# A change to a kernel

A Trainium2 kernel in raw Bass. Each change is traced through the code before it is run; then its result is given, and at the end why.

## The inputs

From the reference program:

~~~python
D_MODEL = 1024
BATCH = 1
SEQ = 256
DEPTH = 2
CTX_LEN = 256
GRID_W = 64
HEAD_DIM = 64
ATTN_WIDTH = D_MODEL // 2
SGU_WIDTH = D_MODEL // 4
FOURIER_WIDTH = D_MODEL // 4
MIX_WIDTH = ATTN_WIDTH + SGU_WIDTH + FOURIER_WIDTH
N_Q_HEADS = ATTN_WIDTH // HEAD_DIM
N_KV_HEADS = N_Q_HEADS // 4
KV_WIDTH = N_KV_HEADS * HEAD_DIM
SGU_HEAD_DIM = 64
N_SGU_HEADS = SGU_WIDTH // SGU_HEAD_DIM
FOURIER_GROUP_DIM = 64
N_FOURIER_GROUPS = FOURIER_WIDTH // FOURIER_GROUP_DIM
IN_WIDTH = ATTN_WIDTH + 2 * KV_WIDTH + 2 * SGU_WIDTH + FOURIER_WIDTH
Q_END = ATTN_WIDTH
K_END = Q_END + KV_WIDTH
V_END = K_END + KV_WIDTH
U_END = V_END + SGU_WIDTH
G_END = U_END + SGU_WIDTH
WINDOW = 128
BLOCK = 128
CHUNK = 128
D_FF = 4 * D_MODEL
ROPE_THETA = 10000.0
EPS = 1e-6
NEG_INF = -1e30
DEPTH_2 = 1
PLE_DIM = 256
LRU_WIDTH = D_MODEL
LRU_BLOCKS = 8
LRU_BLOCK = LRU_WIDTH // LRU_BLOCKS
CONV_WIDTH = 4
LRU_C = 8.0
LRU_A_MIN = 0.9
LRU_A_MAX = 0.999
GLA_HEADS = 4
GLA_RANK = 16
GLA_TAU = 16.0
def setup_inputs(seed=0):
    out = dict(first_inputs(seed))
    for name, value in second_inputs(seed + 1).items():
        if name != "x":
            out[name + "_2"] = value
    return out
def setup_inputs(seed=0):
    import zlib
    import numpy as np
    out = dict(_drawn_inputs(seed))
    spreads = {}
    factors = {'sink': 8.0,
     'b_sgu': 7.235,
     'g_sgu': 36.945,
     'ln2_g_2': 8.696,
     'ln2_b_2': 8.138,
     'w_ple_gate_2': 23.648,
     'b_ple_gate_2': 200.0,
     'p_2': 5.972,
     'w_ple_2': 5.931}
    for name, (base, spread) in spreads.items():
        noise = np.random.default_rng([zlib.crc32(name.encode()), seed]).standard_normal(out[name].shape)
        drawn = base * np.exp(spread * noise) if base else spread * noise
        out[name] = __import__('jax').numpy.asarray(drawn.astype(out[name].dtype))
    for name, factor in factors.items():
        out[name] = (out[name] * factor).astype(out[name].dtype)
    return out
~~~

## The kernel

This version passes the check below. Parts that the changes do not touch are left out, as marked.

~~~python
import math
from contextlib import ExitStack
import numpy as np
import concourse.bass as bass
from concourse import mybir
from concourse.alu_op_type import AluOpType as ALU
F32 = mybir.dt.float32
ACT = mybir.ActivationFunctionType
AX = mybir.AxisListType
NEXP = 32
RING = 6
CW = 4096
def smalls(depth=2):
    one = [("cc", 16), ("ident", 128), ("ropec", 256), ("ropes", 256), ("rot", 128),
           ("bd", 256), ("dftc", 512), ("dfts", 512), ("band", 512)]
    for l in range(depth):
        one += [(f"b_ada{l}", 48), (f"g_pre_mix{l}", 8), (f"g_mix{l}", 8), (f"g_post_mix{l}", 8),
                (f"g_pre_ff{l}", 8), (f"g_post_ff{l}", 8), (f"sink{l}", 16), (f"b_sgu{l}", 256),
                (f"g_sgu{l}", 256), (f"w_sgu{l}", 512)]
    two = [("lev", 1024), ("conv_w", 32), ("conv_b", 8), ("lru_b_r", 8), ("lru_b_i", 8), ("lam", 8),
           ("gla_b", 4), ("gla_g", 2), ("ln1_g", 8), ("ln1_b", 8), ("ln2_g", 8), ("ln2_b", 8),
           ("b_ple", 8), ("b_router", 32), ("b_up", 512), ("w_router", 256), ("w_glr", 128),
# ... lines 23 to 32 left out
    def __init__(self, name, sem, depth=None):
        self.name = name
        self.sem, self.n, self.items, self.seen, self.depth = sem, 0, [], {}, depth
    def wait(self, *toks):
        for t in toks:
            if t is None:
                continue
            if isinstance(t, list):
                self.wait(*t)
                continue
            s, v = t
            if self.seen.get(s.name, 0) < v:
                self.seen[s.name] = v
                self.items.append(lambda e, s=s, v=v: e.wait_ge(s, v))
    def do(self, fn, *toks):
        self.wait(*toks)
        if self.depth and self.n >= self.depth:
            self.wait((self.sem, self.n + 1 - self.depth))
        self.n += 1
        sem = self.sem
        self.items.append(lambda e: fn(e).then_inc(sem, 1))
        return (self.sem, self.n)
    def quiet(self, fn, *toks):
        self.wait(*toks)
        self.items.append(fn)
    def run(self, e):
        self.regs = [e.alloc_register(f"{self.name}_f{i}") for i in range(NEXP)]
        self.over = e.alloc_register(f"{self.name}_over")
        self.emit(e, self.items)
    def emit(self, e, items):
        for i in items:
            if isinstance(i, tuple):
                reg, zero, other = i
                with e.If_cmp(self.over if reg is None else self.regs[reg], 0, "IS_EQ"):
                    self.emit(e, zero)
                with e.Else():
                    self.emit(e, other)
            else:
                i(e)
class Counter:
    def __init__(self, sem):
        self.sem, self.n = sem, 0
def build(nc, A, out):
    (T1, W1), (T2, W2) = smalls()
    ctx = ExitStack()
    with ctx:
        def sb(name, w, p=128):
            return ctx.enter_context(nc.sbuf_tensor(name, [p, w], F32))
        def sem(name):
            return ctx.enter_context(nc.semaphore(name))
        SM1 = sb("SM1", max(W1, W2 + 0))
        XS_ = sb("XS", 4096)
        HN_ = sb("HN", 4096)
        CAT_ = sb("CAT", 4096)
        BIG = sb("BIG", 16384)
        RG = sb("RG", 3 * CW)
        STAT = sb("STAT", 512 * 3)
        MISC = sb("MISC", 1100)
        HOLD = sb("HOLD", 1024)
        SILK = SM1[:, W1:W1 + 256]
        MODT = sb("MODT", 96 * 2 + 16 * 6)
        BD = sb("BDN", 1024, 32)
        PS = ctx.enter_context(nc.psum_tensor("PS", [128, 4096], F32))
# ... lines 96 to 105 left out
        FLAG = ctx.enter_context(nc.sbuf_tensor("FLAG", [1, 40], mybir.dt.int32))
        s_out = sem("s_out")
        def view(t, off, *dims):
            w = int(np.prod(dims))
            a = t[:, off:off + w]
            if len(dims) == 2:
                a = a.rearrange("p (a b) -> p a b", a=dims[0])
            elif len(dims) == 3:
                a = a.rearrange("p (a b c) -> p a b c", a=dims[0], b=dims[1])
            return a
        def s1(n, *dims):
            o, w = T1[n]
            return view(SM1, o, *(dims or (w,)))
        def s2(n, *dims):
            o, w = T2[n]
            return view(SM1, o, *(dims or (w,)))
        def mm(bank_ap, pairs, *waits, start=True, stop=True, last=None, check=True):
            n = len(pairs)
            tok = None
            pe.wait(*waits)
            for i, (l, r) in enumerate(pairs):
                st, sp_ = start and i == 0, stop and i == n - 1
                def f(e, l=l, r=r, st=st, sp_=sp_):
                    return e.matmul(bank_ap, l, r, start=st, stop=sp_, skip_group_check=not check)
                if i < n - 1:
                    pe.quiet(f)
                elif last is not None:
                    last.n += 1
                    pe.quiet(lambda e, f=f: f(e).then_inc(last.sem, 1))
                    tok = (last.sem, last.n)
                else:
                    tok = pe.do(f)
            return tok
        free = [None] * 8
# ... lines 140 to 142 left out
        def take():
            while True:
                b = pool[turn[0] % len(pool)]
                turn[0] += 1
                if b not in opened or free[b] is not wait_of[b]:
                    opened.add(b)
                    wait_of[b] = free[b] = ("open", free[b])
                    return b
        def takes(n):
            while True:
                b = pool[turn[0] % len(pool)]
                if b % n == 0 and all(x not in opened or free[x] is not wait_of[x] for x in range(b, b + n)):
                    return [take() for _ in range(n)]
                turn[0] += 1
        wait_of = [None] * 8
        def fr(b):
            return free[b][1] if isinstance(free[b], tuple) and free[b][0] == "open" else free[b]
        slot_cnt = [0] * RING
        slot_rel = [(0, None)] * 3 + [(1 << 30, None)] * 3
        held = set()
        def ring(s):
            if s < 3:
                return RG[:, s * CW:(s + 1) * CW]
            return BIG[:, (s - 3) * CW:(s - 2) * CW]
        def load_chunk(src, wide=False, extra=(), at=None):
            s = min((x for x in range(RING if wide else 3) if x not in held), key=lambda x: slot_rel[x][0])
            n, tok = slot_rel[s]
            if n == 1 << 30:
                sp.wait(*extra)
            sp.wait(tok)
            slot_cnt[s] += 16
            sp.quiet(lambda e: e.dma_start(ring(s), src).then_inc(s_slot[s], 16))
            if at is None:
                held.add(s)
            else:
                slot_rel[s] = (at, (rel.sem, at))
            return s, (s_slot[s], slot_cnt[s])
        class Last:
            def __init__(self, tk):
                self.s = [x.name for x in s_slot].index(tk[0].name)
                self.sem = rel.sem
            @property
            def n(self):
                return rel.n
            @n.setter
            def n(self, v):
                rel.n = v
                held.discard(self.s)
                slot_rel[self.s] = (v, (rel.sem, v))
        sp.quiet(lambda e: e.dma_start(SM1[:, 0:144], A["sm1"][:, 0:144]).then_inc(s_cc, 16))
        act.quiet(lambda e: e.dma_start(XS_[:, :], A["xs"]).then_inc(s_in, 16))
        t_sm, t_in = (s_sm, 16), (s_in, 16)
        XS = XS_[:, :].rearrange("p (k t) -> p k t", k=8)
        HN = HN_[:, :].rearrange("p (k t) -> p k t", k=8)
        CAT = CAT_[:, :].rearrange("p (k t) -> p k t", k=8)
        ones = MISC[:, 0:128]
        epsb = MISC[:, 128:129]
        o512, o256 = MISC[:, 130:258], MISC[:, 258:386]
        onet = MISC[:, 386:642]
        MX, DN, ES, NM, RD = (MISC[:, 642 + 4 * i:646 + 4 * i] for i in range(5))
        SV = MISC[:, 662:1100]
        t_c = []
        t_c.append(dve.do(lambda e: e.memset(ones, 1.0 / 1024)))
        t_c.append(dve.do(lambda e: e.memset(o512, 1.0 / 512)))
        t_c.append(dve.do(lambda e: e.memset(o256, 1.0 / 256)))
        t_c.append(dve.do(lambda e: e.memset(onet, 1.0)))
        t_const = t_c[-1]
        SILP = HOLD[:, 0:256].rearrange("p (k s) -> p k s", s=32)
        ROW = view(SM1, W1 + 256, 2, 512)
        t = dve.do(lambda e: e.memset(HOLD[:, 0:256], 0.0))
        t_sil = act.do(lambda e: e.activation(SILP[:, :, 0:2], s1("cc", 8, 2), ACT.Silu), (s_cc, 16), t)
        t_sil = act.do(lambda e: e.activation(SILK, HOLD[:, 0:256], ACT.Copy), t_sil)
        row_free = [None, None]
        n_ada = [0]
        def mod(l):
            return MODT[:, 96 * l:96 * l + 96].rearrange("p (j s) -> p j s", s=2)
        def ada(l, c):
            s, tk = load_chunk(A[f"w_ada{l}"][c])
            w = ring(s).rearrange("p (k n) -> p k n", k=8)
            b = take()
            pe.wait(t_sil, tk, fr(b))
            for k in range(8):
                g = k % 4
                f = (lambda e, k=k, g=g, b=b, w=w: e.matmul(banks[b][32 * g:32 * g + 32, :],
                                                            SILK[:, 32 * k:32 * k + 32],
                                                            w[:, k, :], start=k < 4, stop=k >= 4))
                if k < 7:
                    pe.quiet(f)
                else:
                    Last(tk).n += 1
                    pe.quiet(lambda e, f=f: f(e).then_inc(rel.sem, 1))
            q = n_ada[0] % 2
            n_ada[0] += 1
            t = act.do(lambda e: e.activation(ROW[:, q, :], banks[b][:, :], ACT.Copy), (rel.sem, rel.n), row_free[q])
            free[b] = t
            yield 3
            b2 = take()
            pe.wait(t, fr(b2))
            for j in range(4):
                f = lambda e, j=j: e.transpose(banks[b2][:, 128 * j:128 * j + 128], ROW[:, q, 128 * j:128 * j + 128], s1("ident"))
                tok = pe.do(f) if j == 3 else pe.quiet(f)
            row_free[q] = tok
            yield 0
            dst = mod(l)[:, 4 * c:4 * c + 4, :]
            bias = s1(f"b_ada{l}")[:, 4 * c:4 * c + 4].rearrange("p (j o) -> p j o", o=1).broadcast_to([128, 4, 2])
            part = banks[b2][:, :].rearrange("p (j g s) -> p j g s", j=4, g=4)
            sums = MODT[:, 192:200].rearrange("p (j s) -> p j s", s=2)
            dve.wait(t_sm)
            t = dve.do(lambda e: e.tensor_reduce(sums, part[:, :, :, 0:2].rearrange("p j g s -> p j s g"), AX.X, ALU.add), tok)
            free[b2] = t
            return dve.do(lambda e: e.tensor_tensor(dst, sums, bias, ALU.add), t)
        def coef(l, i):
            o = W1 + 1280 + 64 * l + 16 * i
            return SM1[:, o:o + 16].rearrange("p (k s) -> p k s", s=2)
        def gain(l, i, part, g, plus, tok):
            gv = s1(f"{g}{l}").rearrange("p (k o) -> p k o", o=1).broadcast_to([128, 8, 2])
            m = mod(l)[:, 8 * part:8 * part + 8, :]
            return dve.do(lambda e: e.scalar_tensor_tensor(coef(l, i), m, plus, gv, ALU.add, ALU.mult), tok)
        def rstd(bank, T, slot, tok, eps, s=0):
            r = STAT[:, 768 * s + 256 * slot:768 * s + 256 * slot + T]
            me = HOLD[:, 256 * s:256 * s + T]
            tm = HOLD[:, 512 + 256 * s:512 + 256 * s + T]
            ps = banks[bank][:, 0:T]
            a = dve.do(lambda e: e.tensor_scalar(me, ps, eps, None, ALU.add), tok)
            free[bank] = a
            b = act.do(lambda e: e.activation(r, me, ACT.Sqrt), a)
            yield 1
            c = dve.do(lambda e: e.reciprocal(r, r), b)
            d = dve.do(lambda e: e.tensor_tensor(tm, r, r, ALU.mult), c)
            d = dve.do(lambda e: e.scalar_tensor_tensor(tm, tm, -0.5, me, ALU.mult, ALU.mult), d)
            d = dve.do(lambda e: e.scalar_tensor_tensor(r, tm, 1.5, r, ALU.add, ALU.mult), d)
            return r, d
        def meansq(src, dst, ks, T, w, toks, dst_free=None):
            b = take()
            ts = []
            for i, k in enumerate(ks):
                ts.append(act.do(lambda e, k=k: e.activation(dst[:, k, 0:T], src[:, k, 0:T], ACT.Square),
                                 toks[i], dst_free))
            for i, k in enumerate(ks):
                if i % 4 == 0:
                    yield 2
                tok = mm(banks[b][:, 0:T], [(w, dst[:, k, 0:T])], ts[i], fr(b), t_const,
                         start=i == 0, stop=i == len(ks) - 1)
            return b, tok
        class Mean:
            def __init__(self, src, dst, n, w):
                self.src, self.dst, self.n, self.w, self.i, self.due, self.b = src, dst, n, w, 0, None, None
            def add(self, k, tok):
                t = act.do(lambda e: e.activation(self.dst[:, k, :], self.src[:, k, :], ACT.Square), tok)
                self.flush()
                self.due = (k, t)
            def flush(self):
                if self.due is None:
                    return
                if self.b is None:
                    self.b = take()
                k, t = self.due
                self.tok = mm(banks[self.b][:, 0:256], [(self.w, self.dst[:, k, :])], t, fr(self.b), t_const,
                              start=self.i == 0, stop=self.i == self.n - 1)
                self.i += 1
                self.due = None
            def close(self):
                self.flush()
                return self.b, self.tok
        def finish(g):
            while True:
                try:
                    next(g)
                except StopIteration as e:
                    return e.value
        def own(t, s):
            return t[:, :, 256 * s:256 * s + 256]
        def prenorm(l, s, toks, ca, part_sh, tok_c, hn_free, eps=1e-6):
            X, N = own(XS, s), own(HN, s)
            b, tk = yield from meansq(X, N, range(8), 256, ones, toks, hn_free)
            r, tr = yield from rstd(b, 256, 0, tk, eps, s)
            m = mod(l)
            outt = []
            for k in range(8):
                a = dve.do(lambda e, k=k: e.scalar_tensor_tensor(
                    N[:, k, :], X[:, k, :], coef(l, ca)[:, k, s:s + 1], r, ALU.mult, ALU.mult), tr, tk, tok_c)
                outt.append(act.do(lambda e, k=k: e.activation(
                    N[:, k, :], N[:, k, :], ACT.Identity, bias=m[:, 8 * part_sh + k, s:s + 1]), a, tok_c))
            return outt
        def post(l, s, Y, mean, cg, tok_c):
            X = own(XS, s)
            b, tk = mean.close()
            r, tr = yield from rstd(b, 256, 0, tk, 1e-6, s)
            outt = []
            for k in range(8):
                a = dve.do(lambda e, k=k: e.scalar_tensor_tensor(
                    Y[:, k, :], Y[:, k, :], coef(l, cg)[:, k, s:s + 1], r, ALU.mult, ALU.mult), tr, tok_c)
                outt.append(dve.do(lambda e, k=k: e.tensor_tensor(X[:, k, :], X[:, k, :], Y[:, k, :], ALU.add), a))
            return outt, tk
        FFH = view(BIG, 0, 32, 256)
        Q = view(BIG, 8192, 4, 256)
        KZ = view(BIG, 9216, 2, 512)
        V = view(BIG, 10240, 4, 128)
        PT = view(BIG, 10752, 2, 2, 512)
        YM = view(BIG, 10752, 8, 256)
        U = view(BIG, 12800, 2, 256)
        GV = view(BIG, 13312, 2, 256)
        FT = view(BIG, 13824, 2, 256)
        GF = view(BIG, 14336, 2, 2, 256)
        P = view(BIG, 12800, 2, 2, 512)
        TMPA = view(BIG, 15360, 256)
        KR = view(BIG, 15616, 256)
        TMPB = view(BIG, 15872, 512)
        def linear(w, cols, src, T, toks, tk, emit, last_rel):
            for n, c in enumerate(cols):
                b = take()
                tok = mm(banks[b][:, 0:T], [(w[:, k, c:c + 128], src[:, k, 0:T]) for k in range(8)],
                         tk, toks, fr(b), last=Last(tk) if last_rel and n == len(cols) - 1 else None)
                free[b] = emit(n, banks[b][:, 0:T], tok)
        def linears(*a):
            w, cols, src, T, toks, tk, emit, last_rel = a
            for n, c in enumerate(cols):
                linear(w, [c], src, T, toks, tk, lambda _, ps, tok, n=n: emit(n, ps, tok), last_rel and n == len(cols) - 1)
                yield 3.5
        def copy_to(dst, ps, tok, *w):
            return act.do(lambda e: e.activation(dst, ps, ACT.Copy), tok, *w)
        def wchunk(name, c, k=8):
            s, tk = load_chunk(A[name][c])
            return ring(s).rearrange("p (k n) -> p k n", k=k), tk
# ... lines 367 to 372 left out
        def keys_values(l, s, w, tk, hn, rel_last):
            N = own(HN, s)
            ks = slice(256 * s, 256 * s + 256)
            def e_k(n, ps, tok):
                if s == 0:
                    return copy_to(KR, ps, tok, mixed["k"])
                copy_to(KZ[0:64, 0, ks], ps[0:64, :], tok, mixed["kv"], t_kz)
                return copy_to(KZ[64:128, 1, ks], ps[64:128, :], tok)
# ... lines 381 to 405 left out
        def until(*what):
            while what not in done:
                yield 1
        def mix(l, s):
            while (l, 3) not in ada_t:
                yield 1
            N, C = own(HN, s), own(CAT, s)
# ... lines 413 to 420 left out
            def e_q(n, ps, tok):
                t = copy_to(Q[:, n, :], ps, tok, mixed["q"])
                tq.append(t)
                return t
# ... lines 425 to 428 left out
            def e_u(n, ps, tok):
                t = act.do(lambda e: e.activation(U[:, n, :], ps, ACT.Gelu_apprx_tanh), tok, mixed["p"])
                tu.append(t)
                return t
# ... lines 433 to 445 left out
            def e_f(n, ps, tok):
                t = copy_to(FT[:, n, :], ps, tok, mixed["p"])
                tf.append(t)
                return t
# ... lines 450 to 463 left out
            t = dve.do(lambda e: e.tensor_scalar(SV[:, 16:24], SV[:, 0:8], 1.0 / 64, 1e-6, ALU.mult, ALU.add), t)
            t = act.do(lambda e: e.activation(SV[:, 32:40], SV[:, 16:24], ACT.Sqrt), t)
            t = dve.do(lambda e: e.reciprocal(SV[:, 48:56], SV[:, 32:40]), t)
            rb = SV[:, 48:56].rearrange("p (a o) -> p a o", o=1).broadcast_to([128, 8, 64])
# ... lines 468 to 522 left out
            def scores(j, qb):
                bb = takes(2)
                for hf in range(2):
                    tok = mm(banks[bb[hf]][:, 0:wd],
                             [(Q[:, j, qb * 128:qb * 128 + 128], KZ[:, hf, 512 - wd:512])],
                             tq[j], kvt[0][0], kvt[-1][0], fr(bb[hf]))
                return bb, tok
            def small(i):
                par = i % 2
                return [x_[:, 2 * par:2 * par + 2] for x_ in (MX, DN, ES, NM, RD)]
            def soft_a(i, j, qb, bb, tok):
# ... lines 534 to 546 left out
                for hf in range(2):
                    t = act.do(lambda e, hf=hf: e.activation(P[:, par, hf, 0:wd], both[:, hf, 0:wd], ACT.Exp,
                                                            bias=mx[:, hf:hf + 1], scale=0.125,
                                                            accum_out=dn[:, hf:hf + 1]), tn, pr_[par])
                    free[bb[hf]] = t
                    ex.append(t)
                ex.append(act.do(lambda e: e.activation(es, nm, ACT.Exp), td))
                return ex
            def soft_b(i, ex):
                par = i % 2
                mx, dn, es, nm, rd = small(i)
                t = dve.do(lambda e: e.tensor_tensor(rd, dn, es, ALU.add), *ex)
                t = dve.do(lambda e: e.reciprocal(rd, rd), t)
                return [dve.do(lambda e, hf=hf: e.tensor_scalar(P[:, par, hf, 0:wd], P[:, par, hf, 0:wd], rd[:, hf:hf + 1], None, ALU.mult), t)
                        for hf in range(2)]
# ... lines 562 to 625 left out
                def e_y(n, ps, tok, c=c):
                    t = copy_to(YM[:, 4 * c + n, :], ps, tok)
                    mean.add(4 * c + n, t)
                    return t
# ... lines 630 to 642 left out
        def ff(l, s):
            N, C = own(HN, s), own(CAT, s)
# ... lines 645 to 651 left out
                def e_h(n, ps, tok, c=c):
                    k = 4 * c + n
                    a = act.do(lambda e: e.activation(FFH[:, k, :], ps, ACT.Relu), tok, ffh_free[0])
                    h_t.append(act.do(lambda e: e.activation(FFH[:, k, :], FFH[:, k, :], ACT.Square), a))
                    return a
# ... lines 657 to 671 left out
        def kv1():
            yield from until("attention", 0, 0)
            while (1, 3) not in ada_t:
                yield 1
            if (1, 0) not in gains:
                gains[1, 0] = gain(1, 0, 1, "g_pre_mix", 1.0, ada_t[1, 3])
            hn = yield from prenorm(1, 1, xt[1], 0, 0, gains[1, 0], None)
            yield 10
            w, tk = wchunk("w_in1", 1)
            yield from keys_values(1, 1, w, tk, hn, True)
        def adas(l, cs, dt=6):
            for c in cs:
                ada_t[l, c] = yield from ada(l, c)
                yield dt
        def chain(*gs):
            for g in gs:
                yield from g
        def together(*gs):
            clocks = [[0.0, i, g] for i, g in enumerate(gs)]
            while clocks:
                clocks.sort(key=lambda c: c[:2])
                try:
                    clocks[0][0] += next(clocks[0][2])
                except StopIteration:
                    clocks.pop(0)
        def after(g, wait):
            yield wait
            yield from g
# ... lines 700 to 719 left out
        T = 256
        XAP = view(BIG, 0, 8, 260)
        XA = view(BIG, 2080, 8, 256)
        R = view(BIG, 4128, 8, 256)
        S_ = view(BIG, 6176, 8, 256)
        I_ = view(BIG, 8224, 8, 256)
# ... lines 726 to 728 left out
        LG = view(BIG, 14368, 4, 256)
        GLR = view(BIG, 15392, 256)
        ET = HN_[:, 0:2048].rearrange("p (l t) -> p l t", l=8)
        KE = HN_[:, 2048:4096].rearrange("p (l t) -> p l t", l=8)
        QE = CAT_[:, 0:2048].rearrange("p (l t) -> p l t", l=8)
        YB = CAT_[:, 2048:4096].rearrange("p (k t) -> p k t", k=8)
        ACC = view(BIG, 0, 8, 256)
        H = XS[:, :, 0:256]
        SIDE = XS[:, :, 256:512]
        hsrc = x_toks
        def lin2(name, c, emit, T=256, src=XS, toks=None):
            s, tk = load_chunk(A[name][c])
            w = ring(s).rearrange("p (k n) -> p k n", k=8)
            linear(w, [0, 128, 256, 384], src, T, hsrc if toks is None else toks, tk, emit, True)
# ... lines 743 to 746 left out
            def e_xa(n, ps, tok, c=c):
                k = 4 * c + n
                t = act.do(lambda e: e.activation(XAP[:, k, 3:259], ps, ACT.Copy), tok, t_big_free)
                a = dve.do(lambda e: e.tensor_scalar(XA[:, k, :], XAP[:, k, 0:256], cw[:, k, 0:1], cb[:, k:k + 1],
                                                    ALU.mult, ALU.add), t, tz, t_s2)
                for i in range(1, 4):
                    a = dve.do(lambda e, i=i: e.scalar_tensor_tensor(XA[:, k, :], XAP[:, k, i:i + 256], cw[:, k, i:i + 1],
                                                                    XA[:, k, :], ALU.mult, ALU.add), a)
                txa[k] = a
                return t
# ... lines 757 to 759 left out
        YA = S_
        def lin2g(name, c, emit):
            s, tk = load_chunk(A[name][c])
            w = ring(s).rearrange("p (k n) -> p k n", k=8)
            yield from linears(w, [0, 128, 256, 384], XS, 256, hsrc, tk, emit, True)
        def qkv():
            def e_q2(n, ps, tok):
                tq2[n] = act.do(lambda e: e.activation(Q2[:, n, :], ps, ACT.Copy, scale=128.0 ** -0.5), tok)
                return tq2[n]
            yield from lin2g("w_in_2", 4, e_q2)
            def e_k2(n, ps, tok):
                tk2[n] = act.do(lambda e: e.activation(K2[:, n, :], ps, ACT.Copy), tok)
                return tk2[n]
# ... lines 773 to 784 left out
        def lru():
# ... lines 786 to 788 left out
            for k in range(8):
                b = take()
                tok = mm(banks[b][:, 0:256], [(wr_[:, k, :], XA[:, k, :])], txa[k], fr(b), t_s2)
                t = act.do(lambda e, k=k, b=b: e.activation(R[:, k, :], banks[b][:, 0:256], ACT.Sigmoid, bias=br_[:, k:k + 1]), tok, t_s2)
                free[b] = t
                tr_.append(t)
                b = take()
                tok = mm(banks[b][:, 0:256], [(wi_[:, k, :], XA[:, k, :])], fr(b))
                t = act.do(lambda e, k=k, b=b: e.activation(I_[:, k, :], banks[b][:, 0:256], ACT.Sigmoid, bias=bi_[:, k:k + 1]), tok)
                free[b] = t
                ti_.append(t)
# ... lines 800 to 802 left out
            t = act.do(lambda e: e.activation(c0, lam, ACT.Abs), t_s2)
            t = act.do(lambda e: e.activation(c0, c0, ACT.Exp, scale=-1.0), t)
            t = dve.do(lambda e: e.tensor_scalar(c1, c0, 2.0, None, ALU.add), t)
            t = dve.do(lambda e: e.reciprocal(c1, c1), t)
# ... lines 807 to 818 left out
            for k in range(8):
                ts_.append(act.do(lambda e, k=k: e.activation(S_[:, k, :], R[:, k, :], ACT.Tanh, scale=c4[:, k:k + 1]), t_cl, tr_[k]))
            ta_ = []
            for k in range(8):
                ta_.append(act.do(lambda e, k=k: e.activation(R[:, k, :], R[:, k, :], ACT.Exp, scale=c3[:, k:k + 1]), ts_[k]))
            yield 4
            tsq = []
            for k in range(8):
                t = dve.do(lambda e, k=k: e.tensor_scalar(XAP[:, k, 0:256], S_[:, k, :], 1.0, None, ALU.add), ts_[k], txa[k])
                t = dve.do(lambda e, k=k: e.reciprocal(XAP[:, k, 0:256], XAP[:, k, 0:256]), t)
                t = dve.do(lambda e, k=k: e.scalar_tensor_tensor(S_[:, k, :], S_[:, k, :], 2.0, XAP[:, k, 0:256], ALU.mult, ALU.mult), t)
                tsq.append(act.do(lambda e, k=k: e.activation(S_[:, k, :], S_[:, k, :], ACT.Sqrt), t))
            for k in range(8):
                t = dve.do(lambda e, k=k: e.tensor_tensor(I_[:, k, :], I_[:, k, :], XA[:, k, :], ALU.mult), ti_[k])
                t = dve.do(lambda e, k=k: e.tensor_tensor(I_[:, k, :], I_[:, k, :], S_[:, k, :], ALU.mult), t, tsq[k])
                ya_t.append(dve.do(lambda e, k=k: e.tensor_tensor_scan(S_[:, k, :], R[:, k, :], I_[:, k, :], 0.0, ALU.mult, ALU.add), t, ta_[k]))
        def log_gates():
# ... lines 836 to 842 left out
            yield 2
            G4 = ET.rearrange("p l t -> p (l t)")[:, 0:1024].rearrange("p (h t) -> p h t", h=4)
            A4 = ET.rearrange("p l t -> p (l t)")[:, 1024:2048].rearrange("p (h t) -> p h t", h=4)
            tab, tz_ = [], []
            tgl = t
# ... lines 848 to 853 left out
            t = act.do(lambda e: e.activation(A4, G4, ACT.Abs), *tz_)
            t = act.do(lambda e: e.activation(A4, A4, ACT.Exp, scale=-1.0), t)
            t = act.do(lambda e: e.activation(A4, A4, ACT.Ln, bias=1.0), t)
            t = dve.do(lambda e: e.scalar_tensor_tensor(G4, G4, 0.0, A4, ALU.min, ALU.subtract), t)
            t = dve.do(lambda e: e.tensor_scalar(G4, G4, 1.0 / 16, None, ALU.mult), t)
            for h in range(4):
                tlg.append(dve.do(lambda e, h=h: e.tensor_tensor_scan(LG[:, h, :], onet, G4[:, h, :], 0.0, ALU.mult, ALU.add), t))
        GA = SIDE
        def gate(c0_, fn, put):
            for c in range(2):
                def em(n, ps, tok, c=c):
                    return put(4 * c + n, ps, tok)
                yield from lin2g("w_in_2", c0_ + c, em)
        def put_ga(k, ps, tok):
            a = act.do(lambda e: e.activation(GA[:, k, :], ps, ACT.Gelu_apprx_tanh), tok)
            tya[k] = dve.do(lambda e: e.tensor_tensor(YA[:, k, :], YA[:, k, :], GA[:, k, :], ALU.mult), a, ya_t[k])
            return a
        def put_ma(k, ps, tok):
            a = act.do(lambda e: e.activation(XAP[:, k, 0:256], ps, ACT.Sigmoid), tok, ya_t[k])
            tya[k] = dve.do(lambda e: e.tensor_tensor(YA[:, k, :], YA[:, k, :], XAP[:, k, 0:256], ALU.mult), a, tya[k])
            return a
        GB = GA
        def put_go(k, ps, tok):
            tgo[k] = act.do(lambda e: e.activation(GB[:, k, :], ps, ACT.Silu), tok, tya[k])
            return tgo[k]
        def put_mb(k, ps, tok):
            a = act.do(lambda e: e.activation(XAP[:, k, 0:256], ps, ACT.Sigmoid), tok, tya[k])
            tgo[k] = dve.do(lambda e: e.tensor_tensor(GB[:, k, :], GB[:, k, :], XAP[:, k, 0:256], ALU.mult), a, tgo[k])
            return a
        def gla():
            lev = s2("lev", 8, 128)
            gg = s2("gla_g")
            STT = XA.rearrange("p k t -> p (k t)")
            SMK = R.rearrange("p k t -> p (k t)")
            ST = STT[:, 0:384]
            SQO = STT[:, 512:1024].rearrange("p (a t) -> p a t", a=2)
            OC = STT[:, 1024:1536].rearrange("p (a t) -> p a t", a=2)
            t_ke = t_et = None
            t_smr = None
            t_st = None
            for h in range(4):
                dts = []
                for l in range(8):
                    Bq = 1 << l
                    nb = 256 // (2 * Bq)
                    bv = LG[:, h, :].rearrange("p (n b) -> p n b", b=2 * Bq)
                    ref = bv[:, :, Bq - 1:Bq].broadcast_to([128, nb, 2 * Bq])
                    dv = ET[:, l, :].rearrange("p (n b) -> p n b", b=2 * Bq)
                    dts.append(dve.do(lambda e, dv=dv, bv=bv, ref=ref: e.tensor_tensor(dv, bv, ref, ALU.subtract), tlg, t_et))
                yield 3
                t = act.do(lambda e: e.activation(ET, ET, ACT.Abs), dts[-1])
                t = act.do(lambda e: e.activation(ET, ET, ACT.Exp, scale=-1.0), t)
                qb_ = Q2[:, h:h + 1, :].broadcast_to([128, 8, 256])
                kb_ = K2[:, h:h + 1, :].broadcast_to([128, 8, 256])
                tqe = dve.do(lambda e, qb_=qb_: e.tensor_tensor(QE, ET, qb_, ALU.mult), t, tq2[h], t_ke)
                tke = dve.do(lambda e, kb_=kb_: e.tensor_tensor(KE, ET, kb_, ALU.mult), t, tk2[h], t_ke)
                t_et = tke
                yield 9
                for tt in range(2):
                    sl = slice(tt * 128, tt * 128 + 128)
                    if tt:
                        yield 4
                    bs = [take(), take()]
                    toks = []
                    for l in range(8):
                        lh, rh = (KE[:, l, sl], QE[:, l, sl]) if l < 7 else (K2[:, h, sl], Q2[:, h, sl])
                        toks.append(mm(banks[bs[l // 4]][:, (l % 4) * 128:(l % 4) * 128 + 128], [(lh, rh)], tqe, tke, fr(bs[l // 4])))
                    for i in range(2):
                        t = dve.do(lambda e, i=i, bs=bs: e.tensor_tensor(SMK[:, 512 * i:512 * i + 512], banks[bs[i]][:, :],
                                                                 lev[:, 4 * i:4 * i + 4, :].rearrange("p a b -> p (a b)"), ALU.mult), toks[4 * i + 3], t_smr)
                        free[bs[i]] = t
                    t_smr = t = dve.do(lambda e, tt=tt: e.tensor_reduce(ST[:, tt * 128:tt * 128 + 128],
                                                        SMK[:, 0:1024].rearrange("p (l i) -> p i l", l=8), AX.X, ALU.add), t, t_st)
                    if tt == 0:
                        ts0 = t
                yield 3
                b = take()
                tok = mm(banks[b][:, 0:128], [(KE[:, 7, 0:128], QE[:, 7, 128:256])], fr(b))
                t_ke = tok
                ts2 = dve.do(lambda e, b=b: e.tensor_copy(ST[:, 256:384], banks[b][:, 0:128]), tok)
                free[b] = ts2
                yield 1
                b = take()
                for vt in range(2):
                    cs = slice(h * 256 + vt * 128, h * 256 + vt * 128 + 128)
                    mm(banks[b][:, vt * 256:vt * 256 + 128], [(V2[:, 0, cs], ST[:, 0:128])], ts2, t_smr, fr(b), tv2)
                    tok = mm(banks[b][:, vt * 256 + 128:vt * 256 + 256],
                             [(V2[:, 0, cs], ST[:, 256:384]), (V2[:, 1, cs], ST[:, 128:256])])
                t_st = tok
                ov = banks[b][:, :].rearrange("p (a t) -> p a t", a=2)
                tc = act.do(lambda e, ov=ov: e.activation(OC, ov, ACT.Copy), tok, yb_t[2 * h - 1] if h else None)
                free[b] = tc
                bq, tk_ = yield from meansq(OC, SQO, range(2), 256, o256, [tc, tc])
                r, tr = yield from rstd(bq, 256, 0, tk_, 1e-5)
                for vt in range(2):
                    k = 2 * h + vt
                    t = dve.do(lambda e, vt=vt, k=k, r=r: e.scalar_tensor_tensor(YB[:, k, :], OC[:, vt, :], gg[:, vt:vt + 1], r, ALU.mult, ALU.mult), tr)
                    yb_t[k] = t
        together(chain(log_gates(), qkv()), lru())
        together(chain(gate(2, None, put_ga), gate(10, None, put_ma), gate(8, None, put_go), gate(12, None, put_mb)), gla())
        for k in range(8):
            yb_t[k] = dve.do(lambda e, k=k: e.tensor_tensor(YB[:, k, :], YB[:, k, :], GB[:, k, :], ALU.mult), yb_t[k], tgo[k])
        pT = s2("p", 2, 256)
        wp = s2("w_ple", 2, 1024)
        PW = own(HN, 1)
        for k in range(8):
            b = take()
            tok = mm(banks[b][:, 0:256], [(wp[:, i, k * 128:k * 128 + 128], pT[:, i, :]) for i in range(2)], fr(b))
            free[b] = act.do(lambda e, k=k, b=b: e.activation(PW[:, k, :], banks[b][:, 0:256], ACT.Copy), tok, (pe.sem, pe.n), (dve.sem, dve.n))
        ym_t = []
        for k in range(8):
            ym_t.append(dve.do(lambda e, k=k: e.tensor_tensor(YB[:, k, :], YB[:, k, :], YA[:, k, :], ALU.add), yb_t[k], tya[k]))
        AL = 2.0 ** 0.25
        H1 = HN[:, :, 0:256]
        H1f = HN
        def layernorm(Z, zt, dst, g_, b_, sq, extra):
            b = take()
            for k in range(8):
                tok = mm(banks[b][:, 0:256], [(ones, Z[:, k, 0:256])], zt[k], fr(b), start=k == 0, stop=k == 7)
            t = dve.do(lambda e, b=b: e.tensor_copy(HOLD[:, 0:256], banks[b][:, 0:256]), tok)
# ... lines 974 to 980 left out
            for k in range(8):
                a = dve.do(lambda e, k=k: e.scalar_tensor_tensor(Z[:, k, 0:256], Z[:, k, 0:256], s2(g_)[:, k:k + 1], r, ALU.mult, ALU.mult), tr)
                o.append(act.do(lambda e, k=k: e.activation(dst[:, k, 0:256], Z[:, k, 0:256], ACT.Identity, bias=s2(b_)[:, k:k + 1]), a, extra))
            return o
        ztk = []
        for c in range(2):
            def e_z(n, ps, tok, c=c):
                k = 4 * c + n
                t = dve.do(lambda e: e.scalar_tensor_tensor(XS[:, k, 0:256], XS[:, k, 0:256], AL, ps, ALU.mult, ALU.add), tok)
                ztk.append(t)
                return t
# ... lines 992 to 997 left out
        LGT = SV[:, 0:64].rearrange("p (a e) -> p a e", a=2)
        MSK = SV[:, 128:192].rearrange("p (a e) -> p a e", a=2)
        TM = SV[:, 192:256].rearrange("p (a e) -> p a e", a=2)
        GTE = SV[:, 256:320].rearrange("p (a e) -> p a e", a=2)
        EQ = SV[:, 320:384].rearrange("p (a e) -> p a e", a=2)
# ... lines 1003 to 1007 left out
        free[b] = t0
        GT = SV
        gtk = []
        for tt in range(2):
# ... lines 1012 to 1020 left out
            tn = dve.do(lambda e, tt=tt, v1=v1: e.tensor_scalar(c4b[:, tt, 2:3], v1, -1.0, None, ALU.mult), t)
            te = act.do(lambda e, tt=tt: e.activation(TM[:, tt, :], LGT[:, tt, :], ACT.Exp, bias=c4b[:, tt, 2:3]), tn)
            t = dve.do(lambda e, tt=tt: e.tensor_tensor(GTE[:, tt, :], TM[:, tt, :], MSK[:, tt, :], ALU.mult), te)
            t = dve.do(lambda e, tt=tt: e.tensor_reduce(c4b[:, tt, 3:4], GTE[:, tt, :], AX.X, ALU.add), t)
# ... lines 1025 to 1030 left out
        GTT = STAT[0:32, 1024:1280]
        t_gt = copy_to(GTT, banks[b][0:32, 0:256], tok)
        free[b] = t_gt
# ... lines 1034 to 1037 left out
        ACTT = CAT_[:, 0:2048].rearrange("p (k t) -> p k t", k=8)
        GBC = CAT_[:, 2048:2560].rearrange("p (a t) -> p a t", a=2)
        GH = CAT_[:, 2560:3072].rearrange("p (a t) -> p a t", a=2)
        SG = CAT_[:, 3072:3584].rearrange("p (a t) -> p a t", a=2)
        UH = CAT_[:, 3584:4096].rearrange("p (a t) -> p a t", a=2)
# ... lines 1043 to 1053 left out
        def accap(d):
            return banks[acc_b[d // 2]][:, (d % 2) * 256:(d % 2) * 256 + 256]
# ... lines 1056 to 1062 left out
        def dense():
# ... lines 1064 to 1067 left out
            for ex in range(NEXP):
# ... lines 1069 to 1074 left out
                for c in range(4):
                    s, tk = load[ex][c]
                    w = ring(s).rearrange("p (k n) -> p k n", k=8)
                    for j in range(2):
# ... lines 1079 to 1086 left out
                        free[bg] = t1
                        t2 = act.do(lambda e, q=q: e.activation(SG[:, q, :], GH[:, q, :], ACT.Sigmoid, scale=1.702), t1, gh_free[q])
                        t3 = dve.do(lambda e, bu=bu, q=q, ex=ex, f=f: e.tensor_scalar(UH[:, q, :], banks[bu][:, 0:256], bup[:, ex, 8 + f:9 + f], 7.0, ALU.add, ALU.min), tu_)
                        free[bu] = t3
# ... lines 1091 to 1105 left out
        HTM = XS_[:, 0:2048].rearrange("p (a d) -> p a d", a=2)
        XG = [XS_[:, 2048 + 1024 * i:3072 + 1024 * i].rearrange("p (k s) -> p k s", k=8) for i in range(2)]
        AV = CAT_[:, 0:1024]
        AVT = CAT_[:, 1024:2048]
        YV = CAT_[:, 2048:3072]
        SEL = CAT_[:, 3072:3328].rearrange("p (a s) -> p a s", a=2)
        SELG = CAT_[:, 3328:3584].rearrange("p (a s) -> p a s", a=2)
        SCZ = CAT_[:, 3584:4096].rearrange("p (h t) -> p h t", h=2)
        SCF = view(BIG, 15872, 256)
        G1_, S1_, U1_ = (view(BIG, 14336 + 512 * i, 2, 256) for i in range(3))
        BUPR = view(BIG, 12288, 2048)
        LENS = NEXP
        def select(ex, free_s):
            t = free_s
            for tt in range(2):
                t = dve.do(lambda e, tt=tt: e.tensor_scalar(SEL[:, tt, :], IOTA, POS[:, tt, ex:ex + 1], MSK[:, tt, ex:ex + 1],
                                                           ALU.is_equal, ALU.mult), t)
            return t
        def gather(ex, ts, x_free):
            X = XG[ex % 2]
# ... lines 1126 to 1137 left out
        def expert(ex, wide, st):
            xg_t, sel_read, scat_read = st["xg"], st["sel_read"], st["scat"]
            X = XG[ex % 2]
            C = 128 if wide else 64
# ... lines 1142 to 1149 left out
            for c in range(4):
# ... lines 1151 to 1171 left out
                H_ = 2 if wide else 1
# ... lines 1173 to 1176 left out
                t1 = dve.do(lambda e, gh=gh, ps=ps: e.tensor_scalar(gh, ps[:, :, 0, :], 7.0, None, ALU.min), tok)
                t2 = act.do(lambda e, gh=gh, sg=sg: e.activation(sg, gh, ACT.Sigmoid, scale=1.702), t1)
                t3 = dve.do(lambda e, uh=uh, ps=ps: e.tensor_scalar(uh, ps[:, :, 1, :], 7.0, -7.0, ALU.min, ALU.max), tok)
                free[b] = t3
# ... lines 1181 to 1197 left out
            for half in range(2):
                b = take()
                pe.wait(av[2 * half + 1], fr(b))
                W_ = 512 if wide else 256
# ... lines 1202 to 1211 left out
            T_ = AVT[:, 0:8 * C].rearrange("p (k s) -> p k s", k=8)
            yt = []
            for c in range(2):
# ... lines 1215 to 1230 left out
                W_ = 512 if wide else 256
# ... lines 1232 to 1245 left out
        def snap():
            return [(q, q.n, dict(q.seen)) for q in queues], rel.n, list(free), turn[0]
        def restore(sn):
            for q, n, seen in sn[0]:
                q.n, q.seen, q.items = n, dict(seen), []
            rel.n, turn[0] = sn[1], sn[3]
            free[:] = sn[2]
# ... lines 1253 to 1267 left out
        tok = mm(banks[bq_][:, 0:32], [(TRI, MSK[:, 0, :])], gtk, fr(bq_), t_s2)
        tok = mm(banks[bq_][:, 32:64], [(ONE1, MSK[:, 0, :]), (TRI, MSK[:, 1, :])], start=True)
        tok = mm(banks[bq_][:, 64:96], [(ONE1, MSK[:, 0, :]), (ONE1, MSK[:, 1, :])], start=True)
        POS = SV[:, 0:64].rearrange("p (a e) -> p a e", a=2)
        t = dve.do(lambda e: e.tensor_copy(SV[:, 0:64], banks[bq_][:, 0:64]), tok)
        CNT = SV[0:1, 408:440 - 2]
# ... lines 1274 to 1276 left out
        free[bq_] = t_flag
# ... lines 1278 to 1292 left out
            def ld(e, q=q):
                e.load(q.regs, FLAG[0:1, 0:32])
                return e.load(q.over, FLAG[0:1, 32:33])
# ... lines 1296 to 1306 left out
                def go(wide):
                    s_ = dict(st0)
                    expert(ex, wide, s_)
                    ends.append(s_)
# ... lines 1311 to 1314 left out
        after = {q: sem(f"s_{q.name}_z") for q in queues}
        def path(body, tag):
            for q in queues:
                q.sem, q.n = sems[tag][q], 0
            body()
            for q in queues:
                q.wait((q.sem, q.n))
                q.quiet(lambda e: e.sem_inc(s_join, 1))
# ... lines 1323 to 1342 left out
        ZO = CAT_[:, 0:2048].rearrange("p (k t) -> p k t", k=8)
        OUTB = XS[:, :, 0:256]
        fin = []
        for c in range(2):
            s, tk = load_chunk(A["w_ple_gate"][c], True)
            w = ring(s).rearrange("p (k n) -> p k n", k=8)
            def e_p(n, ps, tok, c=c):
                k = 4 * c + n
                a = act.do(lambda e: e.activation(ZO[:, k, :], ps, ACT.Sigmoid, bias=s2("b_ple")[:, k:k + 1]), tok, t_acc)
                t = dve.do(lambda e: e.tensor_tensor(ZO[:, k, :], ZO[:, k, :], PW[:, k, :], ALU.mult), a)
                fin.append(dve.do(lambda e: e.tensor_tensor(ZO[:, k, :], ZO[:, k, :], HN[:, k, 0:256], ALU.add), t))
                return a
# ... lines 1355 to 1360 left out
        def _(e):
            sp.emit(e, sp.items)
        @block.scalar
        def _(e):
            act.run(e)
        @block.vector
        def _(e):
            dve.run(e)
        @block.tensor
        def _(e):
            pe.run(e)
def constants():
# ... lines 1373 to 1379 left out
    c["ropec"] = np.tile(np.cos(ang).T, (2, 1))
    c["ropes"] = np.tile(np.sin(ang).T, (2, 1))
# ... lines 1382 to 1406 left out
def pack(table, width, vals):
    sm = np.zeros((128, width), np.float32)
    for n, (o, w) in table.items():
        v = np.asarray(vals[n])
        v = v.reshape(v.shape[0], -1)
        assert v.shape[1] == w, (n, v.shape, w)
        sm[:v.shape[0], o:o + w] = v
    return sm
def col(v):
    return v.reshape(-1, 128).T
def tiles8(w):
    n = w.shape[1] // 512
    return np.ascontiguousarray(w.reshape(8, 128, n, 512).transpose(2, 1, 0, 3)).reshape(n, 128, 4096)
def layout(inp):
# ... lines 1421 to 1427 left out
    A = {}
# ... lines 1429 to 1478 left out
def kernel(**inputs):
    import concourse.bacc as bacc
    from concourse.bass_utils import run_bass_kernel_spmd as run
    arrays = {k: np.ascontiguousarray(a) for k, a in layout(inputs).items()}
    nc = bacc.Bacc("TRN2", target_bir_lowering=False, num_devices=1)
    A = {n: nc.dram_tensor(f"in_{n}", a.shape, mybir.dt.from_np(a.dtype), kind="ExternalInput").ap() for n, a in arrays.items()}
    out = nc.dram_tensor("out_t", (128, 8, 256), F32, kind="ExternalOutput").ap()
    build(nc, A, out)
    r = run(nc, [{f"in_{n}": a for n, a in arrays.items()}], core_ids=[0])
    o = r.results[0]["out_t"]
    return np.ascontiguousarray(o.transpose(2, 1, 0).reshape(1, 256, 1024))
~~~

## The check

Each version is built for the chip and then run in the instruction-level simulator with its race detector on. The run must end, and the outputs must be finite and agree with the reference within bounds. A version can fail by a data race, a semaphore race, a deadlock, NaN or inf, wrong values, a read of memory that it has not written, or a refusal by the build. The simulator fills memory that was never written with NaN and refuses most reads of bytes that still belong to an earlier tile.

## Change 1, to the kernel above

~~~diff
--- before.py
+++ after.py
@@ -196,7 +196,7 @@
         HN = HN_[:, :].rearrange("p (k t) -> p k t", k=8)
         CAT = CAT_[:, :].rearrange("p (k t) -> p k t", k=8)
         ones = MISC[:, 0:128]
-        epsb = MISC[:, 128:129]
+        epsb = {1e-6: MISC[:, 128:129], 1e-5: MISC[:, 129:130]}
         o512, o256 = MISC[:, 130:258], MISC[:, 258:386]
         onet = MISC[:, 386:642]
         MX, DN, ES, NM, RD = (MISC[:, 642 + 4 * i:646 + 4 * i] for i in range(5))
@@ -206,6 +206,8 @@
         t_c.append(dve.do(lambda e: e.memset(o512, 1.0 / 512)))
         t_c.append(dve.do(lambda e: e.memset(o256, 1.0 / 256)))
         t_c.append(dve.do(lambda e: e.memset(onet, 1.0)))
+        t_c.append(dve.do(lambda e: e.memset(MISC[:, 128:129], 1e-6)))
+        t_c.append(dve.do(lambda e: e.memset(MISC[:, 129:130], 1e-5)))
         t_const = t_c[-1]
         SILP = HOLD[:, 0:256].rearrange("p (k s) -> p k s", s=32)
         ROW = view(SM1, W1 + 256, 2, 512)
@@ -264,8 +266,8 @@
             tm = HOLD[:, 512 + 256 * s:512 + 256 * s + T]
             ps = banks[bank][:, 0:T]
             a = dve.do(lambda e: e.tensor_scalar(me, ps, eps, None, ALU.add), tok)
-            free[bank] = a
-            b = act.do(lambda e: e.activation(r, me, ACT.Sqrt), a)
+            b = act.do(lambda e: e.activation(r, ps, ACT.Sqrt, bias=epsb[eps]), tok, t_const)
+            free[bank] = [a, b]
             yield 1
             c = dve.do(lambda e: e.reciprocal(r, r), b)
             d = dve.do(lambda e: e.tensor_tensor(tm, r, r, ALU.mult), c)
@@ -891,7 +893,7 @@
             t_ke = t_et = None
             t_smr = None
             t_st = None
-            for h in range(4):
+            def decays(h):
                 dts = []
                 for l in range(8):
                     Bq = 1 << l
@@ -900,19 +902,22 @@
                     ref = bv[:, :, Bq - 1:Bq].broadcast_to([128, nb, 2 * Bq])
                     dv = ET[:, l, :].rearrange("p (n b) -> p n b", b=2 * Bq)
                     dts.append(dve.do(lambda e, dv=dv, bv=bv, ref=ref: e.tensor_tensor(dv, bv, ref, ALU.subtract), tlg, t_et))
-                yield 3
                 t = act.do(lambda e: e.activation(ET, ET, ACT.Abs), dts[-1])
-                t = act.do(lambda e: e.activation(ET, ET, ACT.Exp, scale=-1.0), t)
+                return act.do(lambda e: e.activation(ET, ET, ACT.Exp, scale=-1.0), t)
+            t_dec = decays(0)
+            yield 6
+            for h in range(4):
+                t = t_dec
                 qb_ = Q2[:, h:h + 1, :].broadcast_to([128, 8, 256])
                 kb_ = K2[:, h:h + 1, :].broadcast_to([128, 8, 256])
                 tqe = dve.do(lambda e, qb_=qb_: e.tensor_tensor(QE, ET, qb_, ALU.mult), t, tq2[h], t_ke)
                 tke = dve.do(lambda e, kb_=kb_: e.tensor_tensor(KE, ET, kb_, ALU.mult), t, tk2[h], t_ke)
                 t_et = tke
-                yield 9
+                yield 8
                 for tt in range(2):
                     sl = slice(tt * 128, tt * 128 + 128)
                     if tt:
-                        yield 4
+                        yield 5
                     bs = [take(), take()]
                     toks = []
                     for l in range(8):
@@ -926,13 +931,15 @@
                                                         SMK[:, 0:1024].rearrange("p (l i) -> p i l", l=8), AX.X, ALU.add), t, t_st)
                     if tt == 0:
                         ts0 = t
-                yield 3
+                yield 5
                 b = take()
                 tok = mm(banks[b][:, 0:128], [(KE[:, 7, 0:128], QE[:, 7, 128:256])], fr(b))
                 t_ke = tok
                 ts2 = dve.do(lambda e, b=b: e.tensor_copy(ST[:, 256:384], banks[b][:, 0:128]), tok)
                 free[b] = ts2
-                yield 1
+                if h < 3:
+                    t_dec = decays(h + 1)
+                yield 3
                 b = take()
                 for vt in range(2):
                     cs = slice(h * 256 + vt * 128, h * 256 + vt * 128 + 128)
~~~

### Trace

1. The diff, in order.
 - `epsb` becomes a dict over `MISC[:, 128:129]` and `MISC[:, 129:130]`.
 - Two memsets fill those columns ahead of `t_const = t_c[-1]`.
 - In `rstd`, the Sqrt reads PSUM `ps` with `bias=epsb[eps]`, waits on `tok, t_const` instead of `a`, and `free[bank]` becomes the list `[a, b]`.
 - In `gla`, the ET computation becomes `decays(h)`. It is called once before the loop, then for h+1 after `ts2`.
 - Several yields change: 9 to 8, 4 to 5, 3 to 5, 1 to 3, with a `yield 6` before the loop.

2. New columns. `ones` covers 0:128 and `o512` starts at 130, so columns 128 and 129 belong to no printed name other than `epsb`. Each memset writes 128 partitions by one fp32. `t_const` now carries the DVE count of the 1e-5 memset, which covers all five before it. The Sqrt waits on `t_const`, so its bias is written before it is read. A `[128,1]` pointer operand is a legal ACTIVATE bias.

3. Keys. `prenorm` passes the default 1e-6, `post` passes 1e-6, and `gla` passes 1e-5. All three find their key. Part of `layernorm` is left out, so a call from there cannot be judged.

4. Value. Previously r = sqrt(me) with me = ps + eps. Now r = sqrt(ps + bias), the same quantity. `me` is still written by `a` and read in `scalar_tensor_tensor(tm, tm, -0.5, me, ...)`. That op waits on `d`, a later count of the same DVE semaphore than `a`'s, so `me` has landed. The Newton step is unchanged.

5. Could the Sqrt now overwrite `r` while older DVE ops still read it, since its wait on `a` is gone?
 - After `prenorm`, the eight Identity activations each wait on their DVE product, so ACT has already passed all readers of `r`.
 - After `post`, the next squares in `meansq` wait on the `X` adds, which are later on DVE than the readers.
 - In `gla` with h=0, the earlier users have been passed in this way. For h=1, the OC copy waits on `yb_t[1]`; for h=3, on `yb_t[5]`. Each is the last reader of `r` in the previous head.
 - Streams s=0 and s=1 use STAT offsets 0 and 768.
 The overwrite is ordered.

6. List in `free`. `take` wraps it as `("open", [a, b])`, and `fr` unwraps it. `wait` recurses on a list and waits on both tokens. The next matmul into the bank therefore follows both readers.

7. Two readers of one bank. The lines are `a = dve.do(lambda e: e.tensor_scalar(me, ps, eps, None, ALU.add), tok)` and `b = act.do(lambda e: e.activation(r, ps, ACT.Sqrt, bias=epsb[eps]), tok, t_const)`. Both read `ps = banks[bank][:, 0:T]` with T = 256: the same 1 KiB of one 2 KiB bank on all four quadrants. Does anything put one after the other? `a` waits only on `tok`, the last matmul. `b` waits on the same `tok` and on a memset from the kernel's start. Neither carries the other's token. With s=0 in the first `prenorm`, both engines are released by the same PE count, say n: DVE reads columns 0:256 for `me` while ACT reads columns 0:256 for `r`. In `gla` h=0 to h=3, both again wait on `tk_`. On that printed path no schedule imposes an order between the two.

8. Is an unordered pair of reads harmless? In SBUF it would be, but this is PSUM. The Trainium skill's PSUM page states that two engines on one bank × quadrant at once raise `PSUM_COLLISION`, with ScalarE-read against VectorE-read measured among the failing pairs, and that colliding readers mostly return wrong data. The removed wait on `a` was exactly what separated the two accesses: formerly only DVE touched the bank, and ACT read `me` in SBUF. The list in `free` orders only the next writer, not the two readers. The skill does not say whether a race detector counts read against read, and this leaves some doubt.

9. Do other printed consumers also pair two engines on a bank? `e_h` reads `ps` once with ACT and then squares in SBUF. In `expert`, `t1` and `t3` are both DVE, and `t2` reads `gh`. In `rstd` before the change there was one reader. `soft_a` is partly left out, but the printed Exp waits on `tn`. No printed line pairs two unordered engines on one bank, so the passing version gives no sign of tolerance.

10. `decays(h+1)`. It writes ET on DVE after waiting on `t_et`, the `tke` of head h, emitted after `tqe`; both readers of ET have then finished. The matmuls read KE and QE, never ET. Abs waits on `dts[-1]`, and Exp waits on Abs. The next head's `tqe` waits on `t_dec`. For h=0, `t_et` is None and `tlg` orders ET after the log gates, whose G4 and A4 share its bytes. For h=3 there is no call. `decays` reads `t_et` from the enclosing scope at call time, and its own `t` is local. ET is safe.

11. KE and QE. `tqe` and `tke` of h+1 still wait on `t_ke`, the matmul on `KE[:, 7, 0:128]`, which follows the other KE matmuls on PE. This ordering is unchanged.

12. Yields and banks. Every wait in `gla` names a token already emitted, so each queue's order there follows emission order and the moved yields form no cycle. `bs` is freed before its next yield, and the bank of `meansq` is closed by `rstd` before its yield. `linears` takes and frees a bank within one step. At most a few banks are open at once, so `take` finds one.

13. Weighing. The ET hoist, the list in `free`, the bias columns and the reuse of `r` are all ordered. One fault remains: in every `rstd`, the DVE and ACT reads of one PSUM bank are released by the same matmul and have no order between them. It would be met in the first `prenorm`. Since PSUM rules forbid even two reads, the forecast is a bank conflict reported as a race; the residual chance is that the detector treats two reads as harmless.

Verdict before the run: it fails with a data race (chance of passing: 40 in 100).

### Result

The version failed with a data race.

~~~text
PsumBankConflict: PSUM bank conflict (core 0): Activation READ(PS) and the earlier DVE READ(PS) both use PSUM bank 0, partitions 0-31, and nothing orders them: the earlier instruction is DVE instruction #21 and engine Activation is only synchronized with DVE instructions through #10.
Prior Instruction I-5608 : DVE TensorScalarPtr wait:S[s_dve]>=20 out=[dt.float32@HOLD_set+256:[[1024, 128], [1, 256]]] in=[dt.float32@PS_set:[[4096, 128], [1, 256]], 0.000001] op0=AluOpType.add reverse0=False op1=AluOpType.bypass reverse1=False apply_transpose=False is_tensor_scalar_addr=False is_scalar_tensor_tensor=False is_tensor_tensor_scan=False negate_second_output=False  update:S[s_dve]++1
Current Instruction I-702 : ACT Activation wait:S[s_act]>=15 out=[dt.float32@STAT_set+768:[[1536, 128], [1, 256]]] in=[dt.float32@PS_set:[[4096, 128], [1, 256]], dt.float32@MISC_set+128:[[1100, 128], [1, 1]], 1, 0] func=ActivationFunctionType.Sqrt  update:S[s_act]++1
~~~

## Trying a fix

Step 7 found it: the message's DVE TensorScalarPtr (#21) is `a`, the Activation with `MISC_set+128` is `b`, both reading bank 0 of `PS_set`, while Activation has synchronized only through DVE #10. One token between them must be supplied; `a` waiting on `b` keeps the direct Sqrt.

~~~diff
--- before.py
+++ after.py
@@ -266,7 +266,7 @@
             tm = HOLD[:, 512 + 256 * s:512 + 256 * s + T]
             ps = banks[bank][:, 0:T]
-            a = dve.do(lambda e: e.tensor_scalar(me, ps, eps, None, ALU.add), tok)
             b = act.do(lambda e: e.activation(r, ps, ACT.Sqrt, bias=epsb[eps]), tok, t_const)
-            free[bank] = [a, b]
+            a = dve.do(lambda e: e.tensor_scalar(me, ps, eps, None, ALU.add), tok, b)
+            free[bank] = a
             yield 1
             c = dve.do(lambda e: e.reciprocal(r, r), b)
~~~

The DVE read now starts after the Sqrt has finished, so no two engines share the bank, and `a` alone frees it for the next matmul. The Sqrt waits only on tokens already emitted, so no cycle arises. The remaining risk is that ACT no longer waits on `a`: an ACT write in a left-out line may have relied on that order, or the moved yields may expose another pair. The printed reuses of `r` are ordered, so a pass is likely. Chance of passing: 84 in 100.

The patched version passed the check.

The run confirms that the token from `b` to `a` ends the bank conflict and that `free[bank] = a` suffices for the next writer; the patched version was not run on a chip. The patch cures the fault and keeps the direct Sqrt, its bias columns and the hoisted `decays`. It gives up the overlap of the two reads: the DVE queue holds at `a` until the Sqrt ends. No printed line shows another place to mend.

## Why change 1 failed

The deciding rule is on the Trainium skill's PSUM page: no two engines at once on one bank × quadrant, reads against reads included. Before the change, the wait on `a` and the Sqrt's source `me` in SBUF left DVE the only reader. On a chip the fault shows when the reads overlap: the page measured this pairing raising `PSUM_COLLISION` on every execute, with mostly wrong data for the readers. This kernel was not run on a chip.

The trace in hindsight. The forecast was right, by the real cause. Steps 7 and 8 decided it.

Step 7's example "With s=0 in the first `prenorm`" is one instance of the fault; the reported pair has s = 1, as the offsets 256·s in HOLD and 768·s in STAT show.

The result settles step 8's doubt whether the detector counts read against read: it does. Step 3 rightly left `layernorm` unjudged. Step 5's claim about the squares after `post` rests partly on left-out lines; the patched version still has no wait of the Sqrt on `a`, and the check reported no race on `r`. The ET hoist of steps 10 to 12 also stands in the patched version, so it passes the simulator there.

To carry over. When an edit lets ScalarE read a PSUM tile that VectorE also reads, check that a token, direct or through other instructions, puts one read after the other: reads by two engines of one bank × quadrant conflict when nothing orders them, and a list of both tokens in `free` orders only the next writer.
